# A change to a kernel

A Trainium2 kernel in raw Bass. Each change is traced through the code before it is run; then its result is given, and at the end why.

## The inputs

From the reference program:

~~~python
D_MODEL = 1024
BATCH = 1
SEQ = 1024
DEPTH = 1
DEC_BATCH = 8
DEC_SEQ = 4
PAST_LEN = 1024
PAGE_SIZE = 128
HEAD_DIM = 64
NSA_HEADS = 8
FOX_HEADS = 8
MIX_WIDTH = (NSA_HEADS + FOX_HEADS) * HEAD_DIM
NSA_KV_HEADS = 2
NSA_GROUP = NSA_HEADS // NSA_KV_HEADS
CMP_BLOCK = 32
CMP_STRIDE = 16
CMP_HIDDEN = 2 * HEAD_DIM
SLC_BLOCK = 64
N_SELECT = 16
WINDOW = 512
T5_BUCKETS = 32
T5_EXACT = T5_BUCKETS // 2
T5_MAX_DIST = 128
D_FF = -(-8 * D_MODEL // (3 * 256)) * 256
Q_BLOCK = 128
NORM_EPS = 1e-6
NEG_INF = -1e30
FORCE_SCORE = 1e4
FORGET_BIAS_INIT = 3.0
IN_SIZES = (NSA_HEADS * HEAD_DIM,) + (NSA_KV_HEADS * HEAD_DIM,) * 6 + (3 * NSA_HEADS,) + (FOX_HEADS * HEAD_DIM,) * 3 + (FOX_HEADS,)
IN_COLS = sum(IN_SIZES)
kernel_name = 'nsa_fox_hybrid_step'
_drawn_inputs = setup_inputs
def setup_inputs(seed: int = 0) -> dict:
    key = jax.random.key(seed)
    ks = jax.random.split(key, 32)
    def nrm(k, shape, scale=1.0):
        return scale * jax.random.normal(k, shape, jnp.float32)
    def gain(k, shape):
        return 1.0 + nrm(k, shape, 0.05)
    n_pages = PAST_LEN // PAGE_SIZE
    n_pool = (5 * DEC_BATCH * n_pages) // 4
    n_win = min(WINDOW, PAST_LEN)
    page_table = jax.random.permutation(ks[6], n_pool)[: DEC_BATCH * n_pages].reshape(DEC_BATCH, n_pages).astype(jnp.int32)
    return {
        'x_prompt': nrm(ks[0], (BATCH, SEQ, D_MODEL)),
        'x_sample': nrm(ks[1], (DEC_BATCH, DEC_SEQ, D_MODEL)),
        'cache_nsa_kv': nrm(ks[2], (DEPTH, n_pool, PAGE_SIZE, 4, NSA_KV_HEADS, HEAD_DIM)),
        'cache_fox_kv': nrm(ks[3], (DEPTH, n_pool, PAGE_SIZE, 2, FOX_HEADS, HEAD_DIM)),
        'cache_fox_logf': jax.nn.log_sigmoid(FORGET_BIAS_INIT + nrm(ks[4], (DEPTH, n_pool, PAGE_SIZE, FOX_HEADS))),
        'state_win_kv': nrm(ks[5], (DEPTH, DEC_BATCH, n_win, 2, NSA_KV_HEADS, HEAD_DIM)),
        'page_table': page_table,
        'rel_bias': nrm(ks[7], (T5_BUCKETS, NSA_HEADS), 0.5),
        'norm_mix_pre': gain(ks[8], (DEPTH, D_MODEL)),
        'norm_mix_post': gain(ks[9], (DEPTH, D_MODEL)),
        'norm_ffn_pre': gain(ks[10], (DEPTH, D_MODEL)),
        'norm_ffn_post': gain(ks[11], (DEPTH, D_MODEL)),
        'w_in': nrm(ks[12], (DEPTH, D_MODEL, IN_COLS), D_MODEL ** -0.5),
        'b_gate': nrm(ks[13], (DEPTH, 3, NSA_HEADS), 0.1),
        'b_forget': FORGET_BIAS_INIT + nrm(ks[14], (DEPTH, FOX_HEADS), 0.5),
        'cmp_pe': nrm(ks[15], (DEPTH, 2, CMP_BLOCK, HEAD_DIM), 0.1),
        'cmp_w1': nrm(ks[16], (DEPTH, 2, CMP_BLOCK * HEAD_DIM, CMP_HIDDEN), (CMP_BLOCK * HEAD_DIM) ** -0.5),
        'cmp_w2': nrm(ks[17], (DEPTH, 2, CMP_HIDDEN, HEAD_DIM), CMP_HIDDEN ** -0.5),
        'grp_norm_nsa': gain(ks[18], (DEPTH, NSA_HEADS * HEAD_DIM)),
        'grp_norm_fox': gain(ks[19], (DEPTH, FOX_HEADS * HEAD_DIM)),
        'w_o': nrm(ks[20], (DEPTH, MIX_WIDTH, D_MODEL), MIX_WIDTH ** -0.5),
        'w_ffn_gate': nrm(ks[21], (DEPTH, D_MODEL, D_FF), D_MODEL ** -0.5),
        'w_ffn_up': nrm(ks[22], (DEPTH, D_MODEL, D_FF), D_MODEL ** -0.5),
        'w_ffn_down': nrm(ks[23], (DEPTH, D_FF, D_MODEL), D_FF ** -0.5),
    }
def setup_inputs(seed=0):
    import zlib
    import numpy as np
    out = dict(_drawn_inputs(seed))
    spreads = {}
    factors = {}
    for name, (base, spread) in spreads.items():
        noise = np.random.default_rng([zlib.crc32(name.encode()), seed]).standard_normal(out[name].shape)
        drawn = base * np.exp(spread * noise) if base else spread * noise
        out[name] = jnp.asarray(drawn.astype(out[name].dtype))
    for name, factor in factors.items():
        out[name] = (out[name] * factor).astype(out[name].dtype)
    return out
~~~

## The kernel

This version passes the check below. Parts that the changes do not touch are left out, as marked.

~~~python
import numpy as np
import concourse.bass as bass
from concourse import mybir
from contextlib import ExitStack
F32 = mybir.dt.float32
F32R = mybir.dt.float32r
I32 = mybir.dt.int32
ACT = mybir.ActivationFunctionType
ALU = mybir.AluOpType
AX = mybir.AxisListType
P = 128
D = 1024
KD = D // P
T = 1024
QT = T // P
NS, TS = 8, 4
S = NS * TS
N = T + S
# ... lines 19 to 48 left out
    def wait(self, eng, name, i=0, back=0):
        if back and not self.slack:
            return
        eng.wait_ge(self.sem, self.at(name, i, back))
    def done(self, instruction, name):
        assert self.names[self.cursor] == name, (self.names[self.cursor], name)
        self.cursor = (self.cursor + 1) % self.per
        instruction.then_inc(self.sem, 1)
# ... lines 57 to 65 left out
        l.update(n0=n, t0=t, stored0=list(stored))
# ... lines 67 to 76 left out
def program(nc, a, o, c):
# ... lines 78 to 80 left out
    with root:
        def sb(ctx, name, shape, dt=F32):
            return ctx.enter_context(nc.sbuf_tensor(name, shape, dt))
        def sem(name):
            return root.enter_context(nc.semaphore(name))
        psum = root.enter_context(nc.psum_tensor("psum", [P, 8, 512], F32))
# ... lines 87 to 95 left out
        x1_dram = nc.dram_tensor("x1_dram", (N, D), F32).ap()
# ... lines 97 to 107 left out
        with ExitStack() as early:
            q_nsa, k_slc, k_win, v_slc, v_win, k_cmp, v_cmp, query_rows = query_tiles(nc, early)
# ... lines 110 to 113 left out
        with ExitStack() as early:
            low = low_tiles(nc, early)
# ... lines 116 to 121 left out
        with ExitStack() as early:
            squares = last_tiles(nc, early)
# ... lines 124 to 127 left out
        w2_loaded, cleared = sem("b_w2_loaded"), sem("b_cleared")
# ... lines 129 to 136 left out
        env = dict(locals())
        build_a(nc, a, o, c, env)
        middle = root.enter_context(ExitStack())
        env["block"] = middle.enter_context(nc.Block())
        build_b(nc, a, o, c, env)
        with ExitStack() as ffn:
            with ExitStack() as later:
                ffn_out = sb(later, "ffn_out", [P, KD, N])
                x1 = sb(later, "x1", [P, QT, D])
            tiles = ffn_tiles(nc)
            hf_hi = sb(ffn, "hf_hi", [P, KD, N], F32R)
# ... lines 148 to 159 stand in the diff
    return nc.tensor.matmul(dst, w_lo, x_hi, start=False, stop=stop, skip_group_check=onto)
TURN_BANKS = (0, 1, 2, 6, 7)
EARLY = KD * N + 2 * 2 * PAGES * 2 * P
def early_tiles(nc, ctx):
    w1 = ctx.enter_context(nc.sbuf_tensor("w1", [P, 2, CB, P], F32))
    ctx.enter_context(nc.sbuf_tensor("w1_rest", [P, KD * N - 2 * CB * P], F32))
    return w1, ctx.enter_context(nc.sbuf_tensor("chunks", [P, 2, 2, PAGES, 2 * P], F32))
AHEAD = 46200
def ahead_tiles(nc, ctx):
    def sb(name, shape):
        return ctx.enter_context(nc.sbuf_tensor(name, shape, F32))
# ... lines 171 to 177 left out
def key_part_tiles(nc, ctx):
    ctx.enter_context(nc.sbuf_tensor("behind_key_parts", [P, AHEAD + 3240 + 384], F32))
    return [ctx.enter_context(nc.sbuf_tensor(name, [P, T], F32R)) for name in ("key_high", "key_low")]
def page_of(eng, pages, s, p):
    return eng.value_load(pages[0:1, s * PAGES + p:s * PAGES + p + 1], min_val=0, max_val=POOL_PAGES - 1)
def load_sequence(eng, a, pages, chunks, s, done):
    for p in range(PAGES):
        src = a["cache_nsa_kv"][0, bass.ds(page_of(eng, pages, s, p), 1)].rearrange("o p a g d -> (o p) (a g d)")[:, 0:2 * P]
        eng.dma_start(chunks[:, s // 2 % 2, s % 2, p, :], src).then_inc(done, 16)
def build_a(nc, a, o, c, env):
# ... lines 188 to 193 left out
    lf_loaded, w2_loaded, cleared, setup_loaded, new_loaded = (env[k] for k in ("lf_loaded", "w2_loaded", "cleared", "setup_loaded", "new_loaded"))
# ... lines 195 to 200 left out
        def sb(name, shape, dt=F32):
            return ctx.enter_context(nc.sbuf_tensor(name, shape, dt))
# ... lines 203 to 222 left out
        total = sb("total", [P, QT + 1])
        rstd = sb("rstd", [P, N])
        w_ring = sb("w_ring", [P, 2, KD, P])
        w_hi = sb("w_hi", [P, 2, KD, P], F32R)
        w_lo = sb("w_lo", [P, 2, KD, P], F32R)
# ... lines 228 to 231 left out
        x_loaded = [sem(f"x_loaded{t}") for t in range(QT + 1)]
# ... lines 233 to 243 left out
        w_high = sem("w_high")
# ... lines 245 to 254 left out
        block = ctx.enter_context(nc.Block())
# ... lines 256 to 726 left out
        self.bank, self.before = {}, {}
# ... lines 728 to 805 left out
    ident, psum, sem, pages, w1, chunks = (env[k] for k in ("ident", "psum", "sem", "pages", "w1", "chunks"))
    pages_loaded, w1_loaded, chunk_loaded = (env[k] for k in ("pages_loaded", "w1_loaded", "chunk_loaded"))
    zT, oT_dram, kc_dram, vc_dram = (env[k] for k in ("zT", "oT_dram", "kc_dram", "vc_dram"))
    lf_loaded, w2_loaded, cleared, setup_loaded, new_loaded = (env[k] for k in ("lf_loaded", "w2_loaded", "cleared", "setup_loaded", "new_loaded"))
# ... lines 810 to 815 left out
        def sb(name, shape, dt=F32, where=None):
            return (where or ctx).enter_context(nc.sbuf_tensor(name, shape, dt))
# ... lines 818 to 851 left out
        PE = Steps(sem("b_pe"), pe_steps())
        ACTS = Steps(sem("b_act"), act_steps())
        DVE = Steps(sem("b_dve"), dve_steps())
# ... lines 855 to 869 left out
        block = env["block"]
# ... lines 871 to 979 left out
            def bank_of(job):
                before = B.before[job]
                if before is not None:
                    ENG[B.engine[before]].wait(pe, ("ev", before))
                return psum[:, B.bank[job], :]
            def wait_ev(job):
                ENG[B.engine[job]].wait(pe, ("ev", job))
            def rows_of(q):
                return slice(q * 32, (q + 1) * 32)
# ... lines 989 to 1380 left out
                evict_keys(dve, nc.vector.tensor_copy, DVE, ("ks", r, 1))
                weigh("win", r, s_win, 1, 2)
                evict_keys(dve, nc.vector.tensor_copy, DVE, ("ks", r, 3))
# ... lines 1384 to 1387 left out
                evict_keys(dve, nc.vector.tensor_copy, DVE, ("ks", r, 5))
                evict_keys(dve, nc.vector.tensor_copy, DVE, ("ks", r, 7))
# ... lines 1390 to 1402 left out
                DVE.done(nc.vector.tensor_reduce(stat[:, 13:14], choice[:, 1, 0:14], AX.X, ALU.max), ("last", r))
# ... lines 1404 to 1457 left out
NU = len(UNITS)
NP = NU // 2
UNIT_NO = {unit: u for u, unit in enumerate(UNITS)}
MACROS = PAIRS * QT
# ... lines 1462 to 1465 left out
def key_tiles(m, kind):
# ... lines 1467 to 1469 left out
    lo = max(0, i - WIN // P) if kind == "win" else 0
# ... lines 1471 to 1475 left out
def entry_table():
    entries = []
    for u, (hp, m, kind, e) in enumerate(UNITS):
        lo, n = key_tiles(m, kind)
# ... lines 1480 to 1489 left out
    return sum(1 for n in range(g + 1) if ENTRY_ON[n] == engine)
# ... lines 1491 to 1493 left out
def summed_through(p):
    return sum(1 for n in range(p + 1) if UNITS[2 * n][2] != "cmp")
def slot_table():
    first, before, holder, at = [], [], [None] * 4, 0
# ... lines 1498 to 1502 left out
        before.append(max([holder[b] for b in banks if holder[b] is not None], default=None))
# ... lines 1504 to 1506 left out
    return first, before
# ... lines 1508 to 1513 stand in the diff
        if kind == "cmp":
            total += 2
        elif kind == "fox" or key_tiles(m, kind)[1] <= 2:
            total += 0
        else:
            lo, n = key_tiles(m, kind)
# ... lines 1520 to 1564 left out
    def sb(name, shape):
        return ctx.enter_context(nc.sbuf_tensor(name, shape, F32))
    sb("behind_mix", [P, 3 * KD * N + C_FIRST])
    with ExitStack() as same:
        query_rows = same.enter_context(nc.sbuf_tensor("query_rows", [P, 5 * T], F32))
# ... lines 1570 to 1575 left out
        src = rows[(2 * hp + e) * DH + TILE["q_n"] * P:(2 * hp + e + 1) * DH + TILE["q_n"] * P, 0:T]
# ... lines 1577 to 1582 left out
    tiles, rows = slice(half * QT // 2, (half + 1) * QT // 2), slice(half * T // 2, (half + 1) * T // 2)
    done = env["shared_loaded"][half]
# ... lines 1585 to 1610 left out
    def sb(name, shape, dt=F32):
        return ctx.enter_context(nc.sbuf_tensor(name, shape, dt))
    return dict(bias=sb("bias", [P, H, 2 * P]), causal=sb("causal", [P, P]), band=sb("band", [P, P]), decay=sb("decay", [P, 2, 2, T]),
                v_fox=sb("v_fox", [P, 2, QT, 2, DH]), q_fox=sb("q_fox", [P, 2, 2, T]), k_fox=sb("k_fox", [P, 2, 2, T]))
# ... lines 1615 to 1631 left out
def last_tiles(nc, ctx):
    ctx.enter_context(nc.sbuf_tensor("behind_squares", [P, C_END], F32))
    return ctx.enter_context(nc.sbuf_tensor("squares", [P, 2, QT, DH], F32))
def build_c(nc, a, o, c, env, mixT, low, w_o, w_o_loaded, squares):
    (y_prompt, y_sample, nsa_kv_prompt, fox_kv_prompt, logf_prompt, win_kv_prompt,
     nsa_kv_sample, fox_kv_sample, logf_sample, win_kv_sample) = o
    ident, gf_nat, psum = (env[k] for k in ("ident", "gf_nat", "psum"))
# ... lines 1639 to 1645 left out
    q_fox, k_fox, high_fox, v_fox, decay, bias, causal, band = (low[k] for k in ("q_parts", "k_parts", "high_fox", "v_fox", "decay", "bias", "causal", "band"))
    high_nsa = env["high_nsa"]
    ctx = ExitStack()
    with ctx:
        def sb(name, shape, dt=F32):
            return ctx.enter_context(nc.sbuf_tensor(name, shape, dt))
# ... lines 1652 to 1670 left out
        sampled_loaded = sem("c_sampled_loaded")
        scored, part_done, max_done, exp_done = sem("c_scored"), sem("c_part_done"), sem("c_max_done"), sem("c_exp_done")
# ... lines 1673 to 1682 stand in the diff
                return q_nsa[:, (hp + 1) % 2, :, m * P:(m + 1) * P], high_odd[:, 0] if macro % 2 else high_nsa
            i = q_tile(m, "fox")
# ... lines 1685 to 1692 left out
        def wait_place(eng, name):
# ... lines 1694 to 1701 left out
            else:
                CLOSE_ACT.wait(eng, ("mix", which))
        block = env["block"]
# ... lines 1705 to 1723 left out
        def _(pe):
            pe.wait_ge(filled, 2)
            def scores(u):
                hp, m, kind, e = UNITS[u]
                g = hp // 2
                lo, n = key_tiles(m, kind)
# ... lines 1730 to 1770 left out
            def values(p):
# ... lines 1772 to 1789 left out
                lo, n = key_tiles(m, kind)
# ... lines 1791 to 1796 left out
                last.then_inc(summed, 1)
            def natural(macro):
                CLOSE_ACT.wait(pe, ("out", macro))
# ... lines 1800 to 1802 left out
                CLOSE_PE.done(last, ("natural", macro))
            def mix(macro):
                POOL.wait(pe, ("sum", macro, 1))
                wait_place(pe, ("mix", macro))
# ... lines 1807 to 1813 stand in the diff
                            pe.wait_ge(exp_done, SLOT_BEFORE[u] + 1)
# ... lines 1815 to 1820 left out
                if p - 3 in ENDS:
# ... lines 1822 to 1827 stand in the diff
                hp, m, kind, e = UNITS[u]
                n = key_tiles(m, kind)[1] * P
                act.wait_ge(max_done, u + 1)
                if u >= 4:
                    act.wait_ge(turned, entries_of(u - 4)[-1] + 1)
                    if UNITS[u - 4][2] == "cmp":
                        STAT.wait(act, ("total", u - 4))
# ... lines 1835 to 1840 left out
            def copy(g):
                u, at, n = ENTRIES[g]
                hp, m, kind, e = UNITS[u]
                act.wait_ge(turned, g + 1)
                if u >= 4 and kind != "cmp" and UNITS[u - 4][2] != "cmp":
                    act.wait_ge(summed, summed_through((u - 4) // 2))
                dst = cmpT[:, hp % 2, e, 0:n * P] if kind == "cmp" else probsT[:, u % 4, at * P:(at + n) * P]
                nc.scalar.copy(dst, place(("turn", g))[:, 0:n * P]).then_inc(copied["A"], 1)
            def copies(u):
# ... lines 1850 to 1856 stand in the diff
                    src = place(("mix", macro))
                    CLOSE_PE.wait(act, ("mix", macro))
                    nc.scalar.copy(mixT[:, hp, m * P:(m + 1) * P], src[:, 0:P])
# ... lines 1860 to 1867 left out
                if p - 1 in ENDS:
                    macro = ENDS[p - 1]
                    act.wait_ge(summed, summed_through(last_pair(macro)))
                    if macro:
                        CLOSE_PE.wait(act, ("natural", macro - 1))
# ... lines 1873 to 1878 stand in the diff
            pool.wait_ge(filled, 5)
# ... lines 1880 to 1894 left out
            def low_part(of, macro):
                if of == "nsa" and macro == 0:
                    pool.wait_ge(scored, unit_no(0, -1, "cmp", 1) + 1)
                pool.wait_ge(high_set[of], macro + 1)
                q, high = query_of(macro, of)
                POOL.done(nc.gpsimd.tensor_tensor(q, q.bitcast(F32), high[:, :, :].bitcast(F32), ALU.subtract), ("low", of, macro))
# ... lines 1901 to 1920 left out
                POOL.done(nc.gpsimd.tensor_tensor(o_sum[:, f, :], weighed[:, f, 0, :], weighed[:, f, 1, :], ALU.add), ("sum", macro, 0))
# ... lines 1922 to 1926 left out
                POOL.done(nc.gpsimd.tensor_tensor(o_sum[:, f, :], o_sum[:, f, :], weighed[:, f, 2, :], ALU.add), ("sum", macro, 1))
# ... lines 1928 to 1934 left out
                    POOL.done(nc.gpsimd.tensor_tensor(squares[:, :, m, :], squares[:, :, m, :], half, ALU.add), ("total", macro))
# ... lines 1936 to 1938 left out
        def _(dve):
# ... lines 1940 to 1982 left out
            def copy(g):
                u, at, n = ENTRIES[g]
                hp, m, kind, e = UNITS[u]
                dve.wait_ge(turned, g + 1)
                if u >= 4 and kind != "cmp" and UNITS[u - 4][2] != "cmp":
                    dve.wait_ge(summed, summed_through((u - 4) // 2))
                dst = cmpT[:, hp % 2, e, 0:n * P] if kind == "cmp" else probsT[:, u % 4, at * P:(at + n) * P]
                nc.vector.tensor_copy(dst, place(("turn", g))[:, 0:n * P]).then_inc(copied["V"], 1)
# ... lines 1991 to 1996 left out
                STAT.done(nc.vector.tensor_reduce(d, probs[:, u % 4, 0:512].rearrange("p (t n) -> p t n", n=DH), AX.X, ALU.add), ("total", u))
# ... lines 1998 to 2001 left out
            def weigh(macro):
# ... lines 2003 to 2006 left out
                STAT.wait(dve, ("inverse", "macro", macro))
# ... lines 2008 to 2011 left out
                POOL.wait(dve, ("factor", macro))
                CLOSE_PE.wait(dve, ("natural", macro))
# ... lines 2014 to 2016 left out
            def high_part(of, macro):
# ... lines 2018 to 2022 left out
                if of == "fox" and macro == QT // 2:
# ... lines 2024 to 2030 stand in the diff
                if p + 1 == 0:
# ... lines 2032 to 2046 left out
                    weigh(ENDS[p - 2])
                for u in pair_of(p):
# ... lines 2049 to 2059 stand in the diff
            names.append(("m_hi", t + 2))
        if t < QT:
            names.append(("out", t + 1, 0))
        if t == QT:
            names += [("hi", t - 1, 0), ("hi", t - 1, 1)]
        names += [("square_x", t), ("root_x", t)]
        if 0 < t < QT:
            names += [("hi", t - 1, 0), ("hi", t - 1, 1)]
# ... lines 2068 to 2075 stand in the diff
            names.append(("sum", t + 1, 0))
        if t + 2 <= QT:
            names.append(("m_lo", t + 2))
# ... lines 2079 to 2098 left out
NQ = N // 4
KH = KD // 2
def placed(nc, name, address, shape, dt=F32):
    with ExitStack() as ctx:
        ctx.enter_context(nc.sbuf_tensor("behind_" + name, [P, (address - FFN_BASE) // 4], F32))
        return ctx.enter_context(nc.sbuf_tensor(name, shape, dt))
def ffn_tiles(nc):
# ... lines 2106 to 2111 stand in the diff
    put("silu", 112480, [P, 2, N])
    put("gu_ring", 87904, [P, 2, KD, P])
    put("gu_hi", 96096, [P, 2, KD, P], F32R)
    put("gu_lo", 104288, [P, 2, KD, P], F32R)
# ... lines 2116 to 2207 left out
DOWN_STEPS = FT // FG
# ... lines 2209 to 2222 left out
def e_dve_order():
    names = []
    for g in range(DOWN_GROUPS):
        names += [("w_hi", g), ("w_lo", g)] + [("h_lo", g, q) for q in range(FG)]
        half, step = divmod(g, DOWN_STEPS)
# ... lines 2228 to 2232 left out
def e_pe_order():
    names = []
    for g in range(DOWN_GROUPS):
        half, step = divmod(g, DOWN_STEPS)
        names.append(("used", g, 0))
        if step == DOWN_STEPS - 1:
# ... lines 2239 to 2245 stand in the diff
        tiles[k] for k in ("e_total", "down_ring", "down_hi", "down_lo", "x1_last", "e_root", "e_rstd", "e_spare"))
    h_mid, h_first, h_late, h_third, stage = (tiles[k] for k in ("h_mid", "h_first", "h_late", "h_third", "stage"))
    y_out = h_mid[:, :, :].rearrange("p f n -> p (f n)")[:, 0:(QT + 1) * D].rearrange("p (t d) -> p t d", d=D)
    gu_ring, gu_hi, gu_lo, silu = (tiles[k] for k in ("gu_ring", "gu_hi", "gu_lo", "silu"))
# ... lines 2250 to 2254 left out
    t_hi[4], t_lo[4] = hf_hi[:, 0:KH, NH:N], hf_lo[:, 0:KH, NH:N]
    h_dram = env["h_dram"]
    x1_dram, gains, psum, sem, ident, ones, eps = (env[k] for k in ("x1_dram", "gains", "psum", "sem", "ident", "ones", "eps"))
    ctx = ExitStack()
# ... lines 2259 to 2278 stand in the diff
        gu_gained = [sem("e_gate_gained"), sem("e_up_gained")]
        gu_high = [sem("e_gate_high"), sem("e_up_high")]
# ... lines 2281 to 2290 left out
        EA, EV, EP = Steps(sem("e_act"), e_act_order()), Steps(sem("e_dve"), e_dve_order()), Steps(sem("e_pe"), e_pe_order())
        WD = a["w_ffn_down"][0].rearrange("(k p) n -> p k n", p=P)
# ... lines 2293 to 2301 stand in the diff
            if f < 2:
# ... lines 2303 to 2336 left out
        def pair_of(t):
# ... lines 2338 to 2350 stand in the diff
                for t in range(QT + 1):
                    if t == QT - 1:
                        for s in range(2):
# ... lines 2354 to 2360 stand in the diff
                        load(t + 2)
# ... lines 2362 to 2364 left out
                for f in range(1, SINGLE):
# ... lines 2366 to 2368 left out
                    if f == 1:
                        DV.wait(sp, ("lo", QT, 1))
                        load_raw(0)
                        load_raw(1)
                for m in range(2, MATRICES):
                    SV.wait(sp, ("lo", m - 2, 6))
                    load_raw(m)
                sp.wait_ge(x1_stored, 16 * (QT + 1))
                SV.wait(sp, ("lo", MATRICES - 2, 6))
                for g in range(DOWN_GROUPS):
                    half, step = divmod(g, DOWN_STEPS)
# ... lines 2380 to 2392 left out
            def _(pool):
# ... lines 2394 to 2409 left out
                SP.wait(pool, (MATRICES - 1, 6))
# ... lines 2411 to 2444 stand in the diff
                        n = 2 * t + h - 3
                        if n >= 0:
                            DV.wait(pe, ("sum", n // 2, n % 2))
# ... lines 2448 to 2450 left out
                def gate_up(s, b):
                    for k in range(KD):
                        tok = slice(b * NB, (b + 1) * NB)
                        last = product(nc, psum[:, 3 * s + b, 0:NB], gu_hi[:, s, k, :], gu_lo[:, s, k, :], hf_hi[:, k, tok], hf_lo[:, k, tok], k == 0, k == KD - 1)
# ... lines 2455 to 2461 stand in the diff
                DV.wait(pe, ("sum", QT, 1))
# ... lines 2463 to 2465 left out
                DV.wait(pe, ("lo", QT, 1))
# ... lines 2467 to 2475 left out
                def strassen(m, pos):
                    hi, lo = rows_at(pos)
                    fresh = pos in (0, 1, 3)
                    for b in range(2):
                        tok = slice(NQ * b, NQ * b + NQ)
# ... lines 2481 to 2517 left out
                for g in range(DOWN_GROUPS):
                    half, step = divmod(g, DOWN_STEPS)
                    EV.wait(pe, ("w_lo", g))
                    for q in range(FG):
# ... lines 2522 to 2526 left out
                        for c in range(2):
                            for b in range(3):
# ... lines 2529 to 2532 left out
                                tok, col = slice(b * NB, (b + 1) * NB), slice(c * P, (c + 1) * P)
# ... lines 2534 to 2548 left out
                EV.wait(pe, ("sum", HALVES - 1, 0))
# ... lines 2550 to 2558 left out
            @block.scalar
            def _(act):
# ... lines 2561 to 2568 stand in the diff
                    DP.wait(act, ("done", t, h))
                    if t == 0 and h == 0:
# ... lines 2571 to 2596 stand in the diff
                    DV.wait(act, ("sum", t, 1))
                    if t:
                        DA.wait(act, ("square_x", t - 1))
# ... lines 2600 to 2605 left out
                        high(t - 1)
                    DV.wait(act, ("added", t))
# ... lines 2608 to 2614 stand in the diff
                def silu_of(f):
                    act.wait_ge(gu_done[0], f + 1)
# ... lines 2617 to 2624 left out
                def weights_high(m, pos):
                    which = OPERANDS[pos]
                    SV.wait(act, ("S", m, int(which[1])) if which[0] == "S" else ("gained", m))
# ... lines 2628 to 2722 left out
                EP.wait(act, "totals")
                EA.done(nc.scalar.activation(e_root[:, 0:QT], psum[:, 1, TOTALS][:, 0:QT], ACT.Sqrt, bias=eps[:, 0:1], scale=1.0 / D), "rooted")
# ... lines 2725 to 2747 stand in the diff
                    nc.vector.tensor_tensor(gu_ring[:, s], gu_ring[:, s], gains[:, 2, :].unsqueeze(2).to_broadcast([P, KD, P]), ALU.mult).then_inc(gu_gained[s], 1)
                    dve.wait_ge(gu_gained[s], f + 1)
                    nc.vector.tensor_copy(gu_hi[:, s], gu_ring[:, s]).then_inc(gu_high[s], 1)
                    dve.wait_ge(gu_high[s], f + 1)
                    nc.vector.tensor_tensor(gu_lo[:, s], gu_ring[:, s], gu_hi[:, s].bitcast(F32), ALU.subtract).then_inc(gu_split[s], 1)
                def gated(f):
# ... lines 2754 to 2756 left out
                    if f >= 2:
                        dve.wait_ge(h_stored, 16 * f)
# ... lines 2759 to 2783 stand in the diff
                    DV.wait(dve, ("inverse_y", t))
                    part = y[0:n, t % 2, :]
                    DV.done(nc.vector.scalar_tensor_tensor(out=part, in0=part, scalar=y_rstd[0:n, t:t + 1], in1=gain[0:n, :], op0=ALU.mult, op1=ALU.mult), ("scaled", t))
                    DV.wait(dve, ("scaled", t))
                    dve.wait_ge(x_loaded[t % 2], 16 * (t // 2 + 1))
# ... lines 2789 to 2795 left out
                    DA.wait(dve, ("root_x", t))
# ... lines 2797 to 2812 left out
                        SV.done(nc.vector.tensor_tensor(value, plus[0], second, ALU.subtract), ("part", 2, 0))
# ... lines 2814 to 2819 left out
                    SV.done(nc.vector.tensor_tensor(value, plus[0], minus[0], ALU.subtract), ("part", x, 0))
                    SV.wait(dve, ("part", x, 0))
                    SV.done(nc.vector.tensor_tensor(value, value, plus[1], ALU.add), ("part", x, 1))
# ... lines 2823 to 2835 left out
                        SV.done(nc.vector.tensor_tensor(weights(m, f"S{x}"), weights(m, one), weights(m, other), op), ("S", m, x))
                def weights_low(m, pos):
                    SA.wait(dve, ("hi", m, pos))
                    SV.done(nc.vector.tensor_tensor(op_lo[:, pos], weights(m, OPERANDS[pos]), op_hi[:, pos].bitcast(F32), ALU.subtract), ("lo", m, pos))
# ... lines 2840 to 2854 left out
                    EV.done(nc.vector.tensor_copy(down_hi[:, s], down_ring[:, s]), ("w_hi", g))
                    EV.wait(dve, ("w_hi", g))
                    EV.done(nc.vector.tensor_tensor(down_lo[:, s], down_ring[:, s], down_hi[:, s].bitcast(F32), ALU.subtract), ("w_lo", g))
# ... lines 2858 to 2864 left out
                        EV.done(nc.vector.tensor_tensor(sums[:, :], sq[0][:, :], sq[1][:, :], ALU.add), ("sum", 0, 1))
                    else:
                        EV.wait(dve, ("sum", half - 1, 1) if c == 0 else ("sum", half, 0))
                        EV.done(nc.vector.tensor_tensor(sums[:, :], sums[:, :], sq[c][:, :], ALU.add), ("sum", half, c))
# ... lines 2869 to 2998 left out
~~~

## The check

Each version is built for the chip and then run in the instruction-level simulator with its race detector on. The run must end, and the outputs must be finite and agree with the reference within bounds. A version can fail by a data race, a semaphore race, a deadlock, NaN or inf, wrong values, a read of memory that it has not written, or a refusal by the build. The simulator fills memory that was never written with NaN and refuses most reads of bytes that still belong to an earlier tile.

## Change 1, to the kernel above

~~~diff
--- before.py
+++ after.py
@@ -148,12 +148,11 @@
             hf_lo = sb(ffn, "hf_lo", [P, KD, N], F32R)
             w_o_loaded = sem("d_w_o_loaded")
             w_o = [low[name][:, 0, e, :] for name in ("q_fox", "k_fox", "decay") for e in range(2)]
-            w_o += [low["v_fox"][:, 0].rearrange("p t e d -> p (t e d)"), query_rows[:, 4 * T:5 * T]]
+            w_o += [low["v_fox"][:, 0].rearrange("p t e d -> p (t e d)"), tiles["w_o_last"][:, :]]
             with ExitStack() as mixing:
                 mixT = sb(mixing, "mixT", [P, KD, N])
-                build_c(nc, a, o, c, env, mixT, low, w_o, w_o_loaded, squares)
-                middle.close()
-                build_d(nc, a, o, env, mixT, w_o, w_o_loaded, squares, hf_hi, hf_lo, tiles, x1, ffn_out)
+                last = build_c(nc, a, o, c, env, mixT, low, w_o, w_o_loaded, squares)
+                build_d(nc, a, o, env, mixT, w_o, w_o_loaded, squares, hf_hi, hf_lo, tiles, x1, ffn_out, last)
 def product(nc, dst, w_hi, w_lo, x_hi, x_lo, start, stop, onto=False):
     nc.tensor.matmul(dst, w_hi, x_hi, start=start, stop=False, skip_group_check=onto)
     nc.tensor.matmul(dst, w_hi, x_lo, start=False, stop=False, skip_group_check=onto)
@@ -1508,6 +1507,7 @@
 SLOT_BANK, SLOT_BEFORE = slot_table()
 ENDS = {last_pair(macro): macro for macro in range(MACROS)}
 ROUNDS = range(-1, NP + 4)
+CLOSING = NP - 1
 def part_table():
     counts, total = [], 0
     for hp, m, kind, e in UNITS:
@@ -1673,10 +1673,12 @@
         turned, copied = sem("c_turned"), {"A": sem("c_copied_act"), "V": sem("c_copied_dve")}
         summed, weighed_set = sem("c_summed"), sem("c_weighed_set")
         high_set = {"nsa": sem("c_high_nsa"), "fox": sem("c_high_fox")}
+        closing = {}
         CLOSE_PE = Steps(sem("c_close_pe"), [(n, macro) for macro in range(MACROS) for n in ("natural", "mix")])
         CLOSE_ACT = Steps(sem("c_close_act"), [(n, macro) for macro in range(MACROS) for n in ("out", "mix")])
         STAT = Steps(sem("c_stat"), stat_order())
         POOL = Steps(sem("c_pool"), pool_order())
+        closing.update(scored=scored, summed=summed, sampled_loaded=sampled_loaded, CLOSE_PE=CLOSE_PE, CLOSE_ACT=CLOSE_ACT, POOL=POOL)
         def query_of(macro, of):
             hp, m = divmod(macro, QT)
             if of == "nsa":
@@ -1807,7 +1809,7 @@
                 dst = place(("mix", macro))
                 nc.tensor.transpose(dst[:, 0:P], o_sum[:, macro % 2, :], ident[:, :])
                 CLOSE_PE.done(nc.tensor.transpose(dst[:, P:2 * P], weighed[:, macro % 2, 3, :], ident[:, :]), ("mix", macro))
-            for p in ROUNDS:
+            def round_of(p):
                 for e in range(2):
                     for u in pair_of(p + 1)[e:e + 1]:
                         if SLOT_BEFORE[u] is not None:
@@ -1822,6 +1824,9 @@
                     mix(ENDS[p - 3])
                 if 0 <= p - 1 < NP:
                     values(p - 1)
+            for p in range(ROUNDS.start, CLOSING):
+                round_of(p)
+            closing["PE"] = round_of
         @block.scalar
         def _(act):
             def exponent(u):
@@ -1850,7 +1855,7 @@
                 for g in entries_of(u):
                     if ENTRY_ON[g] == "A":
                         copy(g)
-            for p in ROUNDS:
+            def round_of(p):
                 if p - 4 in ENDS:
                     macro = ENDS[p - 4]
                     hp, m = divmod(macro, QT)
@@ -1873,6 +1878,9 @@
                     CLOSE_ACT.done(nc.scalar.copy(outT[:, :, :].rearrange("p k n -> p (k n)"), outs), ("out", macro))
                 for u in pair_of(p + 1)[1:]:
                     exponent(u)
+            for p in range(ROUNDS.start, CLOSING):
+                round_of(p)
+            closing["ACT"] = round_of
         @block.gpsimd
         def _(pool):
             pool.wait_ge(tables_loaded, 48)
@@ -2024,7 +2032,7 @@
                     dve.wait_ge(fox_rest_loaded, 64)
                 q, high = query_of(macro, of)
                 nc.vector.tensor_copy(high[:, :, :], q.bitcast(F32)).then_inc(high_set[of], 1)
-            for p in ROUNDS:
+            def round_of(p):
                 if p + 1 == 5:
                     dve.wait_ge(bias_rest_loaded, 16)
                     nc.vector.tensor_copy(bias_cmp[:, 2:H, 47:63], bias[:, 2:H, 15::16]).then_inc(filled, 1)
@@ -2049,11 +2057,20 @@
                     for g in entries_of(u):
                         if ENTRY_ON[g] == "V":
                             copy(g)
+            for p in range(ROUNDS.start, CLOSING):
+                round_of(p)
+            closing["DVE"] = round_of
+    return closing
 def rows_of(t):
     return P if t < QT else S
+W_ORDER = (0, 1, 2, 3, 4, 7, 5, 6)
+def here(t):
+    return S if t == 0 else P
+def tokens_of(t):
+    return slice(T, N) if t == 0 else slice((t - 1) * P, t * P)
 def d_act_order():
-    names = [("m_hi", 0), "sampled", ("w_hi", 0), ("w_hi", 1), ("w_hi", 2), ("w_hi", 3), ("w_hi", 4), ("w_hi", 5), "rooted", ("w_hi", 6), ("w_hi", 7),
-             ("m_hi", 1), ("out", 0, 0)]
+    names = [("m_hi", 0), ("w_hi", 0), ("w_hi", 1), "sampled", ("w_hi", 2), ("w_hi", 3), ("m_hi", 1), ("w_hi", 4), ("w_hi", 7), "rooted", ("w_hi", 5), ("w_hi", 6),
+             ("out", 0, 0)]
     for t in range(QT + 1):
         names += [("out", t, 1), ("square_y", t), ("root_y", t)]
         if t + 2 <= QT:
@@ -2068,8 +2085,8 @@
         names.append(("hf", t))
     return names + [("hi", QT, 0), ("hi", QT, 1)]
 def d_dve_order():
-    names = [("m_lo", 0), "cleared", "totals", ("w_lo", 0), ("w_lo", 1), ("w_lo", 2), "sampled", ("w_lo", 3), ("w_lo", 4), ("w_lo", 5), ("w_lo", 6), "inverse",
-             ("w_lo", 7), ("m_lo", 1), ("sum", 0, 0)]
+    names = [("m_lo", 0), ("w_lo", 0), ("w_lo", 1), ("w_lo", 2), ("w_lo", 3), "cleared", "totals", ("m_lo", 1), ("w_lo", 4), "sampled", ("w_lo", 7), ("w_lo", 5),
+             "inverse", ("w_lo", 6), ("sum", 0, 0)]
     for t in range(QT + 1):
         names += [("sum", t, 1), ("inverse_y", t), ("scaled", t), ("added", t)]
         if t < QT:
@@ -2106,6 +2123,15 @@
     t = {}
     def put(name, address, shape, dt=F32):
         t[name] = placed(nc, name, address, shape, dt)
+    put("d_m_hi", 121696, [P, 2, KD, P], F32R)
+    put("d_x", 129888, [P, 2, D])
+    put("d_w_hi", 138080, [P, KD, D], F32R)
+    put("d_m_lo", 170848, [P, 2, KD, P], F32R)
+    put("d_y", 179040, [P, 2, D])
+    put("d_gain", 187232, [P, D])
+    put("d_w_lo", 191328, [P, KD, D], F32R)
+    put("w_o_last", 213088, [P, D])
+    put("d_stats", 228192, [P, 6 * (QT + 1)])
     put("snaps", 87904, [P, 3, NH])
     put("stage", 95584, [P, 2, N])
     put("h_first", 104032, [P, 2, N])
@@ -2239,7 +2265,7 @@
             names.append(("first", half))
         names.append(("used", g, 1))
     return names + ["totals"] + [("turned", t) for t in range(QT + 1)]
-def build_d(nc, a, o, env, mixT, w_o, w_o_loaded, squares, hf_hi, hf_lo, tiles, x1, yT):
+def build_d(nc, a, o, env, mixT, w_o, w_o_loaded, squares, hf_hi, hf_lo, tiles, x1, yT, closing):
     outputs = [o[0][0, t * P:(t + 1) * P, :] for t in range(QT)] + [o[1].rearrange("s t d -> (s t) d")]
     h_parts, sq = [tiles[f"h_parts{q}"] for q in range(FG)], [tiles[f"e_sq{c}"] for c in range(2)]
     sums, down_ring, down_hi, down_lo, x1_last, e_root, e_rstd, spare = (
@@ -2259,20 +2285,11 @@
     with ctx:
         def sb(name, shape, dt=F32):
             return ctx.enter_context(nc.sbuf_tensor(name, shape, dt))
-        x = sb("d_x", [P, 2, D])
-        m_hi = sb("d_m_hi", [P, 2, KD, P], F32R)
-        m_lo = sb("d_m_lo", [P, 2, KD, P], F32R)
-        gain = sb("d_gain", [P, D])
-        y = sb("d_y", [P, 2, D])
-        w_hi = sb("d_w_hi", [P, KD, D], F32R)
-        w_lo = sb("d_w_lo", [P, KD, D], F32R)
-        sb("d_squares", [P, D])
+        x, m_hi, m_lo, gain, y, w_hi, w_lo = (tiles[k] for k in ("d_x", "d_m_hi", "d_m_lo", "d_gain", "d_y", "d_w_hi", "d_w_lo"))
         junk = squares[:, :, :, :].rearrange("p g m d -> p (g m d)")
-        group = sb("d_group", [P, 2, QT + 1])
-        y_total = sb("d_y_total", [P, QT + 1])
-        x_total = sb("d_x_total", [P, QT + 1])
-        y_rstd = sb("d_y_rstd", [P, QT + 1])
-        x_rstd = sb("d_x_rstd", [P, QT + 1])
+        group = tiles["d_stats"][:, 0:2 * (QT + 1)].rearrange("p (g t) -> p g t", g=2)
+        y_total, x_total, y_rstd, x_rstd = (tiles["d_stats"][:, n * (QT + 1):(n + 1) * (QT + 1)] for n in range(2, 6))
+        scored, summed, sampled_loaded, CLOSE_PE, CLOSE_ACT, CLOSE_POOL = (closing[k] for k in ("scored", "summed", "sampled_loaded", "CLOSE_PE", "CLOSE_ACT", "POOL"))
         sampled = y[:, 0, 0:KD * S].rearrange("p (k n) -> p k n", k=KD)
         x_loaded, gain_loaded, x1_stored = [sem(f"d_x_loaded{s}") for s in range(2)], sem("d_gain_loaded"), sem("d_x1_stored")
         gu_loaded = [sem("e_gate_loaded"), sem("e_up_loaded")]
@@ -2293,9 +2310,9 @@
         GU = [a[n][0].rearrange("(k p) n -> p k n", p=P) for n in ("w_ffn_gate", "w_ffn_up")]
         DA, DV, DP = Steps(sem("d_act"), d_act_order()), Steps(sem("d_dve"), d_dve_order()), Steps(sem("d_pe"), d_pe_order())
         def bank_of(t, h, g):
-            return psum[0:rows_of(t), 2 * ((2 * t + h) % 3) + g, :]
+            return psum[0:here(t), 2 * ((2 * t + h) % 3) + g, :]
         def group_of(t, g):
-            return group[0:rows_of(t), g, QT - 1 - t if g and t < QT else t][:, None]
+            return group[0:here(t), g, QT if t == 0 else QT - t if g else t - 1][:, None]
         def down_bank(half, c, b):
             return (6 * half + 3 * c + b) % 8
         def h_tile(f):
@@ -2338,13 +2355,16 @@
             b = TURN_PAIRS[t % 4]
             return psum[0:rows_of(t), b:b + 2, :].rearrange("p b n -> p (b n)")
         def turned_in(t, b):
-            return psum[:, 6 + b, :].rearrange("p (q n) -> p q n", q=4)[:, :, 0:rows_of(t)]
-        with nc.Block() as block:
+            return psum[:, 6 + b, :].rearrange("p (q n) -> p q n", q=4)[:, :, 0:here(t)]
+        block = env["block"]
+        if True:
             @block.sync
             def _(sp):
                 def load(t):
-                    src = a["x_prompt"][0, t * P:(t + 1) * P, :] if t < QT else a["x_sample"].rearrange("s t d -> (s t) d")
-                    sp.dma_start(x[0:rows_of(t), t % 2, :], src).then_inc(x_loaded[t % 2], 16)
+                    src = a["x_prompt"][0, tokens_of(t), :] if t else a["x_sample"].rearrange("s t d -> (s t) d")
+                    sp.dma_start(x[0:here(t), t % 2, :], src).then_inc(x_loaded[t % 2], 16)
+                CLOSE_PE.wait(sp, ("mix", MACROS - 1))
+                CLOSE_POOL.wait(sp, ("total", MACROS - 1))
                 load(0)
                 sp.dma_start(gain[:, :], a["norm_mix_post"].to_broadcast([P, D])).then_inc(gain_loaded, 16)
                 load(1)
@@ -2354,7 +2374,7 @@
                             DV.wait(sp, ("m_lo", QT))
                             sp.dma_start(gu_ring[:, s], GU[s][:, :, 0:P]).then_inc(gu_loaded[s], 16)
                     DV.wait(sp, ("added", t))
-                    sp.dma_start(x1_dram[t * P:t * P + rows_of(t), :], x[0:rows_of(t), t % 2, :]).then_inc(x1_stored, 16)
+                    sp.dma_start(x1_dram[tokens_of(t), :], x[0:here(t), t % 2, :]).then_inc(x1_stored, 16)
                     if t + 2 <= QT:
                         sp.wait_ge(x1_stored, 16 * t + 16)
                         DA.wait(sp, ("hf", t))
@@ -2411,34 +2431,45 @@
                 pool.dma_start(h_late[:, :, :], h_dram[15:20].rearrange("f p n -> p f n")).then_inc(h_loaded[5], 16)
             @block.tensor
             def _(pe):
+                round_of = closing["PE"]
                 def step(t, h, ks):
-                    cols, n = slice(512 * h, 512 * h + 512), rows_of(t)
+                    cols, n = slice(512 * h, 512 * h + 512), here(t)
                     for k in ks:
                         last = product(nc, bank_of(t, h, k // 4), m_hi[:, t % 2, k, 0:n], m_lo[:, t % 2, k, 0:n], w_hi[:, k, cols], w_lo[:, k, cols],
-                                       k % 4 == 0, k % 4 == 3)
+                                       k % 4 == 0, k == (6 if t == 0 and k >= 4 else k // 4 * 4 + 3))
                     return last
+                def first_tile(ks):
+                    for k in ks:
+                        DV.wait(pe, ("w_lo", k))
+                        for h in range(2):
+                            last = step(0, h, (k,))
+                            if k == W_ORDER[-1]:
+                                DP.done(last, ("done", 0, h))
                 def turn(t):
                     DA.wait(pe, ("hf", t))
                     if t:
                         DV.wait(pe, ("lo", t - 1, 1))
-                    n = rows_of(t)
+                    n = here(t)
                     for b in range(2):
                         for q in range(4):
                             k = 4 * b + q
                             last = nc.tensor.transpose(turned_in(t, b)[:, q, :], y[0:n, t % 2, k * P:(k + 1) * P], ident[0:n, 0:n])
                         DP.done(last, ("turned", t, b))
+                round_of(CLOSING)
+                round_of(CLOSING + 1)
+                round_of(CLOSING + 2)
+                DV.wait(pe, ("m_lo", 0))
+                first_tile(W_ORDER[0:2])
+                round_of(CLOSING + 3)
+                first_tile(W_ORDER[2:4])
+                round_of(CLOSING + 4)
+                CLOSE_ACT.wait(pe, ("mix", MACROS - 1))
                 DA.wait(pe, "sampled")
                 for g in range(2):
                     for k in range(4):
                         last = nc.tensor.matmul(psum[0:S, 6, g:g + 1], sampled[:, 4 * g + k, :], ones[:, 0:1], start=(k == 0), stop=(k == 3))
                 DP.done(last, "sampled")
-                DV.wait(pe, ("m_lo", 0))
-                for k in range(KD):
-                    DV.wait(pe, ("w_lo", k))
-                    for h in range(2):
-                        last = step(0, h, (k,))
-                        if k == KD - 1:
-                            DP.done(last, ("done", 0, h))
+                first_tile(W_ORDER[4:])
                 for t in range(1, QT + 1):
                     DV.wait(pe, ("m_lo", t))
                     for h in range(2):
@@ -2455,7 +2486,7 @@
                     return last
                 turn(QT - 1)
                 pe.wait_ge(gu_split[0], 1)
-                DV.wait(pe, ("lo", 5, 1))
+                DV.wait(pe, ("lo", 6, 1))
                 gate_up(0, 0)
                 gate_up(0, 1)
                 pe.wait_ge(gu_split[1], 1)
@@ -2561,8 +2592,7 @@
                 def m_high(t):
                     if t >= 2:
                         DP.wait(act, ("done", t - 2, 1))
-                    n = rows_of(t)
-                    DA.done(nc.scalar.copy(m_hi[:, t % 2, :, 0:n], mixT[:, :, t * P:t * P + n]), ("m_hi", t))
+                    DA.done(nc.scalar.copy(m_hi[:, t % 2, :, 0:here(t)], mixT[:, :, tokens_of(t)]), ("m_hi", t))
                 def w_high(k):
                     DA.done(nc.scalar.activation(w_hi[:, k, :], w_o[k], ACT.Copy, scale=gains[:, 4, k:k + 1]), ("w_hi", k))
                 def out(t, h):
@@ -2571,26 +2601,38 @@
                         DV.wait(act, "inverse")
                     if t >= 2 and h == 0:
                         DP.wait(act, ("turned", t - 2, 1))
-                    DA.done(nc.scalar.activation(y[0:rows_of(t), t % 2, 512 * h:512 * h + 512], bank_of(t, h, 0), ACT.Copy, scale=group_of(t, 0)), ("out", t, h))
+                    DA.done(nc.scalar.activation(y[0:here(t), t % 2, 512 * h:512 * h + 512], bank_of(t, h, 0), ACT.Copy, scale=group_of(t, 0)), ("out", t, h))
                 def square(src, total, t, name):
-                    n = rows_of(t)
+                    n = here(t)
                     DA.done(nc.scalar.activation(junk[0:n, :], src[0:n, t % 2, :], ACT.Square, accum_out=total[0:n, t:t + 1]), ("square_" + name, t))
                     DA.wait(act, ("square_" + name, t))
                     DA.done(nc.scalar.activation(total[0:n, t:t + 1], total[0:n, t:t + 1], ACT.Sqrt, bias=eps[0:n, 0:1], scale=1.0 / D), ("root_" + name, t))
                 def high(t):
-                    n = rows_of(t)
                     for b in range(2):
                         DP.wait(act, ("turned", t, b))
-                        DA.done(nc.scalar.copy(hf_hi[:, 4 * b:4 * b + 4, t * P:t * P + n], turned_in(t, b)), ("hi", t, b))
+                        DA.done(nc.scalar.copy(hf_hi[:, 4 * b:4 * b + 4, tokens_of(t)], turned_in(t, b)), ("hi", t, b))
+                round_of = closing["ACT"]
+                act.wait_ge(sampled_loaded, 16)
+                act.wait_ge(w_o_loaded, 16 * KD)
                 m_high(0)
+                act.wait_ge(scored, NU)
+                w_high(0)
+                round_of(CLOSING)
+                w_high(1)
+                round_of(CLOSING + 1)
+                act.wait_ge(summed, summed_through(NP - 1))
                 DA.done(nc.scalar.activation(sampled, mixT[:, :, T:N], ACT.Square), "sampled")
-                for k in range(6):
-                    w_high(k)
+                w_high(2)
+                w_high(3)
+                for p in range(CLOSING + 2, CLOSING + 5):
+                    round_of(p)
+                m_high(1)
+                w_high(4)
+                w_high(7)
                 DV.wait(act, "sampled")
                 DA.done(nc.scalar.activation(group[:, :, :], group[:, :, :], ACT.Sqrt, bias=eps[:, 0:1], scale=1.0 / (4 * P)), "rooted")
-                for k in range(6, KD):
-                    w_high(k)
-                m_high(1)
+                w_high(5)
+                w_high(6)
                 out(0, 0)
                 for t in range(QT + 1):
                     out(t, 1)
@@ -2608,7 +2650,7 @@
                     square(x, x_total, t, "x")
                     if 0 < t < QT:
                         high(t - 1)
-                    n = rows_of(t)
+                    n = here(t)
                     DV.wait(act, ("inverse_x", t))
                     DA.done(nc.scalar.activation(y[0:n, t % 2, :], x[0:n, t % 2, :], ACT.Copy, scale=x_rstd[0:n, t:t + 1]), ("hf", t))
                 high(QT)
@@ -2725,23 +2767,23 @@
                 EA.done(nc.scalar.activation(e_root[0:S, QT:QT + 1], psum[0:S, 1, TOTALS][:, QT:QT + 1], ACT.Sqrt, bias=eps[0:S, 0:1], scale=1.0 / D), "rooted_s")
             @block.vector
             def _(dve):
+                round_of = closing["DVE"]
                 def m_low(t):
-                    n = rows_of(t)
+                    n = here(t)
                     DA.wait(dve, ("m_hi", t))
-                    DV.done(nc.vector.tensor_tensor(m_lo[:, t % 2, :, 0:n], mixT[:, :, t * P:t * P + n], m_hi[:, t % 2, :, 0:n].bitcast(F32), ALU.subtract), ("m_lo", t))
+                    DV.done(nc.vector.tensor_tensor(m_lo[:, t % 2, :, 0:n], mixT[:, :, tokens_of(t)], m_hi[:, t % 2, :, 0:n].bitcast(F32), ALU.subtract), ("m_lo", t))
                 def w_low(k):
                     DA.wait(dve, ("w_hi", k))
                     DV.done(nc.vector.scalar_tensor_tensor(out=w_lo[:, k, :], in0=w_o[k], scalar=gains[:, 4, k:k + 1], in1=w_hi[:, k, :].bitcast(F32),
                                                            op0=ALU.mult, op1=ALU.subtract), ("w_lo", k))
                 def total(t, h):
                     DA.wait(dve, ("out", t, h))
-                    part = y[0:rows_of(t), t % 2, 512 * h:512 * h + 512]
+                    part = y[0:here(t), t % 2, 512 * h:512 * h + 512]
                     DV.done(nc.vector.scalar_tensor_tensor(out=part, in0=bank_of(t, h, 1), scalar=group_of(t, 1), in1=part, op0=ALU.mult, op1=ALU.add), ("sum", t, h))
                 def low(t):
-                    n = rows_of(t)
                     for b in range(2):
                         DA.wait(dve, ("hi", t, b))
-                        tok = slice(t * P, t * P + n)
+                        tok = tokens_of(t)
                         DV.done(nc.vector.tensor_tensor(hf_lo[:, 4 * b:4 * b + 4, tok], turned_in(t, b), hf_hi[:, 4 * b:4 * b + 4, tok].bitcast(F32), ALU.subtract), ("lo", t, b))
                 def split_weights(f, s):
                     dve.wait_ge(gu_loaded[s], f * 16 + 16)
@@ -2759,25 +2801,33 @@
                     for b in range(3):
                         last = nc.vector.tensor_tensor(dst[:, b * NB:(b + 1) * NB], psum[:, 3 + b, 0:NB], silu[:, 0, b * NB:(b + 1) * NB], ALU.mult)
                     last.then_inc(h_ready, 1)
+                round_of(CLOSING)
+                dve.wait_ge(summed, summed_through(NP - 1))
                 m_low(0)
+                w_low(0)
+                for p in range(CLOSING + 1, CLOSING + 5):
+                    round_of(p)
+                for k in range(1, 4):
+                    w_low(k)
                 DV.done(nc.vector.memset(group[:, :, QT:QT + 1], 1.0), "cleared")
+                CLOSE_POOL.wait(dve, ("total", MACROS - 1))
                 DV.done(nc.vector.tensor_reduce(group[:, :, 0:QT], squares[:, :, :, :], AX.X, ALU.add), "totals")
-                for k in range(3):
-                    w_low(k)
+                m_low(1)
+                w_low(4)
                 DP.wait(dve, "sampled")
                 DV.wait(dve, "cleared")
                 DV.done(nc.vector.tensor_copy(group[0:S, :, QT], psum[0:S, 6, 0:2]), "sampled")
-                for k in range(3, 7):
-                    w_low(k)
+                CLOSE_PE.wait(dve, ("mix", MACROS - 1))
+                w_low(7)
+                w_low(5)
                 DA.wait(dve, "rooted")
                 DV.done(nc.vector.reciprocal(group[:, :, :], group[:, :, :]), "inverse")
                 DV.wait(dve, "inverse")
-                w_low(7)
-                m_low(1)
+                w_low(6)
                 total(0, 0)
                 dve.wait_ge(gain_loaded, 16)
                 for t in range(QT + 1):
-                    n = rows_of(t)
+                    n = here(t)
                     total(t, 1)
                     DA.wait(dve, ("root_y", t))
                     DV.done(nc.vector.reciprocal(y_rstd[0:n, t:t + 1], y_total[0:n, t:t + 1]), ("inverse_y", t))
~~~

### Trace

1. The hunks, in order.
 - `program`: the last `w_o` row moves from `query_rows[:, 4 * T:5 * T]` to `tiles["w_o_last"]`. `middle.close()` between C and D goes, and `last` is handed to `build_d`.
 - `build_c`: `CLOSING = NP - 1`; three engine loops become `round_of(p)`, run up to NP-2 and exported in `closing`.
 - Orders: `d_act_order`, `d_dve_order` and `W_ORDER` change; `here` and `tokens_of` put the 32 sample rows at t = 0.
 - `ffn_tiles`: nine D tiles at fixed addresses. `build_d`: views of them, in the old block.
 - SP, PE, ACT and DVE: D work is interleaved with the five last C rounds; one PE wait changes to `("lo", 6, 1)`.

2. Addresses per partition. m_hi: 2*8*128*4 = 8192, 121696 to 129888. x: 8192, to 138080. w_hi: 8*1024*4 = 32768, to 170848. m_lo to 179040, y to 187232, gain (4096) to 191328, w_lo to 224096. `d_stats` is 6*9*4 = 216 bytes, 228192 to 228408, below 229376. The gap from 224096 is 4096 bytes, the size of `squares` (2*8*64*4) and of the removed placeholder `d_squares`.

3. Does `w_o_last`, 213088 to 217184, overlap anything? w_lo row k starts at 191328 + 4096k. Row 5 is 211808 to 215904 and row 6 is 215904 to 220000, so both overlap it. It is row 7 of `w_o`. DVE runs `w_low(7)`, then `w_low(5)`, then `w_low(6)`, so the DVE read precedes the overwrite on that queue. ACT reads it in `w_high(7)`; `w_low(5)` waits for `("w_hi", 5)`, a later value of the same semaphore. The reordering by `W_ORDER` fits this overlap. The remaining pair is a read and then a write on one VectorE queue; the Trainium skill's page on VectorE warns of same-engine read-after-write, and this is the other direction. The DMA that fills the row is in left-out lines of `build_c`, and its wait is not printed.

4. Do the five rounds all run, once per engine? The C loops run p = -1 to NP-2. PE runs CLOSING, +1, +2, +3, +4; ACT runs CLOSING, +1, then `range(CLOSING + 2, CLOSING + 5)`; DVE runs CLOSING, then `range(CLOSING + 1, CLOSING + 5)`. The old range ended at NP+3 = CLOSING+4. Complete.

5. Names against `done` calls, which `Steps` asserts. ACT: m_hi 0, w_hi 0, 1, sampled, w_hi 2, 3, m_hi 1, w_hi 4, 7, rooted, w_hi 5, 6, out(0,0). The code issues exactly that. DVE: m_lo 0, w_lo 0, 1, 2, 3, cleared, totals, m_lo 1, w_lo 4, sampled, w_lo 7, 5, inverse, w_lo 6, sum(0,0). This matches too. On PE, `done` for tile 0 is emitted only at k = `W_ORDER[-1]` = 6, after "sampled", as before.

6. Can the engines wait in a circle?
 - ACT's `w_high(0)` needs `scored` = NU. Scores of pair p+1 end with round NP-2, already issued by PE.
 - PE's `first_tile((0, 1))` needs w_lo 1, which DVE issues after its five rounds. DVE's `weigh(ENDS[p - 2])` for the last macro falls in round NP+1 and waits for `("natural", macro)`. The call to `natural` lies in a left-out line; placed no later than round NP+1 = CLOSING+2, it precedes `first_tile`. It needs ACT's "out" of round NP = CLOSING+1, which ACT reaches after w_hi 0 and 1.
 - PE's `mix` of the last macro is `p - 3`, round NP+2 = CLOSING+3, after w_lo 0 and 1; neither waits for mix in the printed lines.
 - ACT's copy of mix is round CLOSING+4; w_hi 2 and 3 come before it, so `first_tile((2, 3))` can run.
 - DVE's `m_low(1)` needs m_hi 1, after that copy. PE's "sampled" needs w_lo 2 and 3, which precede. DVE's `w_low(5)` needs w_hi 5, after "rooted", which needs DVE's "sampled", already issued. The chain runs forward.

7. PSUM banks of tile 0: `2 * ((2t + h) % 3) + g`, so h = 0 has banks 0 and 1 and h = 1 has 2 and 3. Rows k = 0..3 use banks 0 and 2 while C's last mix is still open; k >= 4 comes after `CLOSE_ACT.wait(pe, ("mix", MACROS - 1))`. Could an older reader still hold bank 0 or 2? w_lo 1 follows DVE's rounds. Score readers precede `m_high(0)` on ACT, and PE waits for m_lo 0, which waits for m_hi 0, but w_lo 0 alone comes earlier than DVE's `weigh`. Row k = 0 could therefore begin after w_lo 0. The banks of `natural` and `mix` are set in left-out `place` lines, so whether either is 0 or 2 is not shown.

8. Accumulation of tile 0: k = 0 starts banks 0 and 2, k = 3 stops them. Then 4 starts banks 1 and 3, and the order 4, 7, 5, 6 stops at 6, as `k == (6 if t == 0 and k >= 4 ...)` says. Other tiles stop at 3 and 7. A start in another bank leaves these open sums alone, since the Trainium skill's PSUM page gives the zero region as the one bank.

9. First reads. `m_high(0)` reads `mixT[:, :, T:N]` after `sampled_loaded` 16. Weights are read after `w_o_loaded` 16*8 = 128. `m_high(1)` reads tokens 0..127, the m = 0 columns, while the ACT copy just ahead of it writes m = 7 columns. Tile 8 reads m = 7 in `m_high(8)`, which waits for done(6, 1), and PE had waited for the last CLOSE_ACT mix. That gives a semaphore path for the newest data.

10. The token permutation. `group_of`: t = 0 gives QT; g = 0 gives t-1; g = 1 gives QT-t, equal to the old QT-1-(t-1). x, x1_dram, hf_hi and hf_lo all use `tokens_of`. gate_up block 1 ends at token 2*352 = 704, inside tokens 640..767, which is t = 6; the wait became `("lo", 6, 1)`. Block 2 also reads tile 0 and tile 8; `("lo", QT, 1)` remains for that, and tile 0 is earlier in the DVE queue.

11. New writes over C's memory without the old block end. x and gain load only after mix and total of the last macro. `sampled` in y and m_lo wait for `summed`. w_lo 1..3 follow DVE's rounds, w_lo 4 follows the POOL total, and w_lo 5..7 follow mix. m_hi follows `sampled_loaded`, `w_o_loaded` and ACT's earlier exponents, each behind `max_done`. The C tile addresses are left out, so each guard can be checked only for consistency; they are graded like a memory map. `sampled` in y is read by PE before done(0, 0), which `out(0, 0)` awaits, and `junk` overwrites squares only after "totals" and "inverse".

12. Weighing. No printed line breaks order, names, banks or indices. The riskiest new access is the row `w_o_last` inside w_lo rows 5 and 6, closed by `w_low(7)` coming before `w_low(5)` and by the wait for `("w_hi", 5)`. Should it fail, a data race over C's hidden tiles, such as the DMA into `w_o_last`, would be met first. The forecast is a pass.

Verdict before the run: it passes the check (chance of passing: 68 in 100).

### Result

The version failed with a data race.

~~~text
RaceCondition: Single-core race (core 0)
READ(mixT) without proper synchronization with prior op WRITE(mixT) which is Activation instruction #799, but this READ is only synchronized with Activation instructions through #794.
Prior Instruction I-22926 : ACT TensorCopy out=[dt.float32@mixT_set+7392:[[8448, 128], [1, 128]]] in=[dt.float32@psum_set+3200:[[4096, 128], [1, 128]]]  update:S[c_close_act]++1
Current Instruction I-22927 : ACT TensorCopy out=[dt.float32r@d_m_hi_set+1024:[[2048, 128], [1, 1024]]] in=[dt.float32@mixT_set:[[8448, 128], [1056, 8], [1, 128]]]  update:S[d_act]++1
~~~

## Trying a fix

The message has ACT #799 (I-22926), updating `c_close_act`, write 128 elements per partition at mixT+7392. A mixT row is KD * N = 8 * 1056 elements, and 7392 = 7 * 1056, so the write is k = 7, tokens 0..127. I-22927 is `m_high(1)`: its output starts at 1024, slot 1, and it reads all eight k at those tokens, synchronized only through #794. The removed `QT - 1 - t` in `group_of` says that the second head group runs in reverse, so the last macro likely fills tile 0 there. Step 9 took it for m = 7 columns alone. The change put `m_high(1)` straight behind the last round on ACT without a wait, and took away the block end between them. ACT must wait for its own `("mix", MACROS - 1)` before that read; `m_low(1)` is then covered through `("m_hi", 1)`, as are later tiles.

~~~diff
--- before.py
+++ after.py
@@ -2627,4 +2627,5 @@
                 for p in range(CLOSING + 2, CLOSING + 5):
                     round_of(p)
+                CLOSE_ACT.wait(act, ("mix", MACROS - 1))
                 m_high(1)
                 w_high(4)
~~~

The wait names the increment that #799 itself makes, and that copy stands earlier on the same ACT queue, so no circle arises and no order list changes. Every later mixT read on ACT follows it, and each DVE read follows an ACT `m_hi`. No space is used. The remaining risk is a second race that this one hid, over the C tiles whose addresses are not printed or over banks 0 and 2 in the early rows of tile 0; that weighs moderately. Chance of passing: 77 in 100.

The patched version failed with a data race.

~~~text
RaceCondition: Single-core race (core 0)
WRITE(d_w_lo) without proper synchronization with prior op READ(w_o_last) which is DVE instruction #1259, but this WRITE is only synchronized with DVE instructions through #1258.
Prior Instruction I-24051 : DVE TensorScalarPtr wait:S[d_act]>=9 out=[dt.float32r@d_w_lo_set+7168:[[8192, 128], [1, 1024]]] in=[dt.float32@w_o_last_set:[[1024, 128], [1, 1024]], dt.float32@gains_set+39:[[48, 128], [1, 1]], dt.float32@d_w_hi_set+7168:[[8192, 128], [1, 1024]]] op0=AluOpType.mult reverse0=False op1=AluOpType.subtract reverse1=False apply_transpose=False is_tensor_scalar_addr=False is_scalar_tensor_tensor=True is_tensor_tensor_scan=False negate_second_output=False  update:S[d_dve]++1
[cut]
~~~

### A second try, on top of the first

The mixT race is gone and one that it hid shows: the first cause held. DVE #1259 (I-24051) is `w_low(7)`: its output starts at 7168 = 7 * 1024 and it reads `w_o_last`. The DVE write of `d_w_lo` that fails is synchronized only through #1258; the message is cut before naming it. By bytes, `w_o_last` is 213088 to 217184, row 5 is 211808 to 215904 and row 6 is 215904 to 220000, so it is likely `w_low(5)`, next on the queue. Step 3 found the overlap but let queue order close the read-then-write pair. The change put the tile there, and `("w_hi", 5)` orders only ACT's read. DVE must wait for its own `("w_lo", 7)` before `w_low(5)`; `w_low(6)` follows that wait, so one serves both rows.

~~~diff
--- before.py
+++ after.py
@@ -2821,4 +2821,5 @@
                 CLOSE_PE.wait(dve, ("mix", MACROS - 1))
                 w_low(7)
+                DV.wait(dve, ("w_lo", 7))
                 w_low(5)
                 DA.wait(dve, "rooted")
~~~

The wait names the increment of #1259 itself, issued just before on the same queue, so it adds no circle and leaves `d_dve_order` as it is. Rows 5 and 6 are then both written after the read of `w_o_last` has ended. The rows before 5 do not reach that tile. A third fault may still show in the later tiles, whose first wait chains the permutation changed, or in reused memory of left-out lines; this weighs less than before. Chance of passing: 77 in 100.

The patched version passed the check.

The patched version passed, and was not run on a chip. Each wait names the instruction it has to follow, so both faults are cured: the mixT race did not return once the first wait was in, and the race on `w_o_last` did not return once the second was in. The second message is cut before it names its write, but the printed lines leave only `w_low(5)`. Of the two rows that overlap `w_o_last`, row 6 is written after `DV.wait(dve, "inverse")`, a later count of the semaphore that `w_low(7)` increments. Before `w_low(5)`, the wait for `("w_hi", 5)` reaches back, through "rooted" on ACT, only to DVE's "sampled" copy, which stands just before `w_low(7)`; that fits #1258. Given up is only the freedom of two neighbouring pairs to overlap; the merged block and `W_ORDER` stay.

## Why change 1 failed

The case turns on one rule, taken from the two messages: between two compute instructions on one ScalarE or VectorE queue, program order orders neither a read after that engine's own write nor a write after its own read. Each needs a block end or an explicit drain between the two, or a wait for the earlier instruction's increment, or for one that is itself ordered after that instruction, on this engine or through another. The Trainium skill's VectorE page warns of the first kind, with measured stale reads.

Before the change, `middle.close()` and D's own `nc.Block()` stood between C's last copy and the first D read. The last weight row lay in `query_rows`, and `w_lo` was a tile allocated on its own, so the second pair did not arise in this form.

On a chip the outcome of the first pair is unclear: row 7 comes after 896 other elements, about 746 ns at the 0.833 ns each of the skill's ScalarE page, so the write may have landed; not run.

The trace in hindsight. Step 9 went wrong: "`m_high(1)` reads tokens 0..127, the m = 0 columns, while the ACT copy just ahead of it writes m = 7 columns." It placed the two instructions side by side and then took both halves of the mix from the one printed line, `mixT[:, hp, m * P:(m + 1) * P], src[:, 0:P]`. The second half, `dst[:, P:2 * P]`, needs a copy too, and its tile was never asked for.

The printed code pointed to the reversal: C calls `i = q_tile(m, "fox")`, and `group_of` takes `QT - t if g`, so for t = 1 the fox squares sit at index 7, the last macro's m. Step 10 recomputed that index as a harmless renaming without asking why g = 1 runs backwards.

Step 9's path through the PE wait on the last mix holds for `m_high(8)`, which waits for PE's done(6, 1), but `m_high(1)` has no wait at all.

Step 3 had the second fault in hand: it computed the overlap and named the pair as a read and then a write, then set the page's warning aside because it covers the other direction. Step 12 called the pair closed by queue order and by the wait for `("w_hi", 5)`. That wait follows ACT's read of `w_o_last` in `w_high(7)`, but not DVE's read in `w_low(7)`. The second run refused it, and the patched version, with a wait there, passed. The first try looked at mixT alone and left this printed pair unmended.

To carry over. When a change removes a block end or places one tile over another, demand a semaphore path from the earlier access to the later one, even when both stand on one ScalarE or VectorE queue (between two compute instructions there, an explicit drain serves too), for a read after a write and for a write after a read. The wait may be for the earlier access's own increment or for one ordered after it, also through another engine.
